# A change to a kernel

A Trainium2 kernel in raw Bass. Each change is traced through the code before it is run; then its result is given, and at the end why.

## The inputs

From the reference program:

~~~python
D_MODEL = 1024
BATCH = 1
SEQ = 256
DEPTH = 2
DEC_BATCH = 1
DEC_SEQ = 1024
PAST_LEN = 512
GRID_W = 64
HEAD_DIM = 64
NA_HEADS = 4
NA_KH = 8
NA_KW = 16
DIFF_HEADS = 4
DIFF_QK_DIM = 32
DIFF_V_DIM = 2 * DIFF_QK_DIM
FNET_GROUPS = 4
FNET_GROUP_DIM = 64
SWA_HEADS = 4
SWA_KV_HEADS = 2
SWA_WINDOW = 128
D_FF = 4 * D_MODEL
Q_BLOCK = 128
ROPE_BASE = 10000.0
NORM_EPS = 1e-6
NEG_INF = -1e30
NA_WIDTH = NA_HEADS * HEAD_DIM
DIFF_QK_WIDTH = DIFF_HEADS * 2 * DIFF_QK_DIM
DIFF_WIDTH = DIFF_HEADS * DIFF_V_DIM
FNET_WIDTH = FNET_GROUPS * FNET_GROUP_DIM
SWA_WIDTH = SWA_HEADS * HEAD_DIM
SWA_KV_WIDTH = SWA_KV_HEADS * HEAD_DIM
MIX_WIDTH = NA_WIDTH + DIFF_WIDTH + FNET_WIDTH + SWA_WIDTH
IN_WIDTH = 3 * NA_WIDTH + 2 * DIFF_QK_WIDTH + DIFF_WIDTH + FNET_WIDTH + SWA_WIDTH + 2 * SWA_KV_WIDTH
kernel_name = 'hybrid_diffusion_prefix_trunk_step'
~~~

The reference program's inputs, by name, type and shape:

~~~text
x_prompt: float32 [1, 256, 1024]
x_sample: float32 [1, 1024, 1024]
cache_na_k: float32 [1, 2, 512, 4, 64]
cache_na_v: float32 [1, 2, 512, 4, 64]
cache_diff_k: float32 [1, 2, 512, 4, 64]
cache_diff_v: float32 [1, 2, 512, 4, 64]
cache_swa_k: float32 [1, 2, 512, 2, 64]
cache_swa_v: float32 [1, 2, 512, 2, 64]
c: float32 [1, 1024]
c_ctx: float32 [1024]
w_ada: float32 [2, 1024, 6144]
b_ada: float32 [2, 6144]
norm1_g: float32 [2, 1024]
norm2_g: float32 [2, 1024]
w_in: float32 [2, 1024, 2304]
na_rpb: float32 [2, 4, 15, 31]
diff_lq1: float32 [2, 32]
diff_lk1: float32 [2, 32]
diff_lq2: float32 [2, 32]
diff_lk2: float32 [2, 32]
diff_subln_g: float32 [2, 64]
w_fourier: float32 [2, 256, 256]
swa_sink: float32 [2, 4]
w_out: float32 [2, 1024, 1024]
w_mlp1: float32 [2, 1024, 4096]
w_mlp2: float32 [2, 4096, 1024]
final_g: float32 [1024]
~~~

## The kernel

This version passes the check below. Parts that the changes do not touch are left out, as marked.

~~~python
import math
from collections import namedtuple
from contextlib import ExitStack
import numpy as np
import concourse.bass as bass
from concourse import mybir
F32 = mybir.dt.float32
F32R = mybir.dt.float32r
ALU = mybir.AluOpType
ACT = mybir.ActivationFunctionType
AX = mybir.AxisListType
P = 128
# ... lines 13 to 159 left out
        at = STEP0[j] - PIECE_LEAD
# ... lines 161 to 330 left out
def trunk(nc, I, O):
    ctx = ExitStack()
    ctx.enter_context(nc.allow_non_contiguous_dma(reason="small vectors are laid over the partitions"))
    def sem(name):
        return ctx.enter_context(nc.semaphore(name))
# ... lines 336 to 442 left out
    q1, q2, k1, k2, vv = [], [], [], [], []
    for s in range(2):
        for lst, nm, shp, dt in ((q1, "q1", [P, TOK], F32R), (q2, "q2", [96, TOK], F32R), (k1, "k1", [P, KEYS], F32R),
                                 (k2, "k2", [96, KEYS], F32R), (vv, "vv", [P, KEYS // P, P], F32)):
# ... lines 447 to 468 left out
        sb.append(a)
    assert off <= C0
    cur["c"] = TMP
    swa_q, swa_k = put("swa_q", [P, 384]), put("swa_k", [P, 384])
    sink_rows = put("sink_rows", [P, 2, P])
    mp = [put(f"mp{i}", [P, 4, 4]) for i in range(2)]
    mcol = [put(f"mcol{i}", [P, 4], F32R) for i in range(2)]
    fc_r, o = at("fc_r", [P, FKT, 256], F32, cur["c"])
    flip, o = at("flip", [P, P], F32, o)
    dft_col, _ = at("dft_col", [P, FKT + 1], F32, o)
    f_col, _ = at("f_col", [P, 2], F32, o + 32)
    cur["c"] += 2 * 640 * 4
    g_neg, _ = at("g_neg", [P, 2, 256], F32, cur["c"])
    junk = put("junk", [P, 2, 384])
    o_raw = [put(f"o_raw{i}", [P, TOK]) for i in range(2)]
    rden = put("rden", [P, TOK])
    den_c, den_1, den_r = put("den_c", [P, TOK // P]), put("den_1", [P, TOK // P]), put("den_r", [P, TOK // P])
    p_sink = put("p_sink", [P, 512])
    sn_t = prob + [p_sink]
    ao_hi = [put(f"ao_hi{i}", [P, 512], F32R) for i in range(NCH)]
    ao_lo = [put(f"ao_lo{i}", [P, 512], F32R) for i in range(NCH)]
    fin_xr = temps[1].xr
    y_nat, _ = at("y_nat", [P, TOK // P, D], F32, W0)
    bank = ctx.enter_context(nc.psum_tensor("bank", [P, 8, 512], F32))
    def scratch(name, shape):
        return nc.dram_tensor(name, shape, F32).ap()
    s_q = {k: scratch(f"s_q{k}", [2, 256, TOK]) for k in "ABD"}
    s_k = {k: scratch(f"s_k{k}", [2, 256 if k != "D" else P, KEYS]) for k in "ABD"}
    s_v = scratch("s_v", [TOK, 1024])
    s_o = scratch("s_o", [2, D, TOK])
    s_den, s_rden = scratch("s_den", [16, TOK]), scratch("s_rden", [16, TOK])
    s_ones = scratch("s_ones", [1, KEYS])
    s_toe = scratch("s_toe", [DEPTH, 4, 2, GRID_W, BR * GRID_W])
    toe_neg, toe_in = sem("toe_neg"), sem("toe_in")
    phase, ones_in = sem("phase"), sem("ones_in")
    seen = sem("seen")
    const_in = sem("const_in")
    xin = [sem(f"xin{i}") for i in range(NCH)]
    late_in, zeroed = sem("late_in"), sem("zeroed")
    cond_rdy, cond_e, cond_d = sem("cond_rdy"), sem("cond_e"), sem("cond_d")
    ada_in = [sem(f"ada_in{i}") for i in range(4)]
    ada_rows, ada_copied, ada_cols, ada_mods = sem("ada_rows"), sem("ada_copied"), sem("ada_cols"), sem("ada_mods")
    half_in, half_used = [sem(f"half_in{i}") for i in range(2)], [sem(f"half_used{i}") for i in range(2)]
    bcol_in = sem("bcol_in")
    nx_in, nx_mac, nx_sum, nx_mods = sem("nx_in"), sem("nx_mac"), sem("nx_sum"), sem("nx_mods")
    xt_full, xt_free = sem("xt_full"), sem("xt_free")
    small_in, small_rdy, mod_rdy = sem("small_in"), sem("small_rdy"), sem("mod_rdy")
    stage_full, whi_rdy, wlo_rdy, w_used = sem("stage_full"), sem("whi_rdy"), sem("wlo_rdy"), sem("w_used")
    n_acc = sem("n_acc")
    n_sq, n_squ, n_std, n_rs, n_t, n_hi, n_lo = (sem("n_sq"), sem("n_squ"), sem("n_std"), sem("n_rs"), sem("n_t"),
                                                 sem("n_hi"), sem("n_lo"))
    z_full = sem("z_full")
    zf_rdy, rp_full, rp_1, rp_2, zr_rdy, zhi_rdy, zlo_rdy = (sem("zf_rdy"), sem("rp_full"), sem("rp_1"), sem("rp_2"),
                                                             sem("zr_rdy"), sem("zhi_rdy"), sem("zlo_rdy"))
    z_out = [sem(f"z_out{i}") for i in range(2)]
    vn_rdy = sem("vn_rdy")
    zv_rdy, xn_rdy, xn_out = sem("zv_rdy"), sem("xn_rdy"), [sem(f"xn_out{i}") for i in range(2)]
    vn_out = [sem(f"vn_out{i}") for i in range(2)]
    rope_in = [sem(f"rope_in{i}") for i in range(2)]
    cache_in = sem("cache_in")
    f_in = sem("f_in")
    f_flip, f_fold = sem("f_flip"), sem("f_fold")
    f_gp, f_g, f_full, f_ev, f_o, f_hi, f_lo = (sem("f_gp"), sem("f_g"), sem("f_full"), sem("f_ev"), sem("f_o"), sem("f_hi"),
                                                sem("f_lo"))
    a_init, a_tab, identr_rdy = sem("a_init"), sem("a_tab"), sem("identr_rdy")
    head_in = [sem(f"head_in{i}") for i in range(2)]
# ... lines 535 to 541 stand in the diff
    den_out, den_in, den_rdy, rden_out, rden_in = (sem("den_out"), sem("den_in"), sem("den_rdy"), sem("rden_out"),
                                                   sem("rden_in"))
    ao_h, ao_l, o_diff = sem("ao_h"), sem("ao_l"), sem("o_diff")
    ao_out = [sem(f"ao_out{i}") for i in range(NCH)]
    den_inv = sem("den_inv")
    sn_sq, sn_full, sn_std, sn_r, sn_o = sem("sn_sq"), sem("sn_full"), sem("sn_std"), sem("sn_r"), sem("sn_o")
    lam_d, lam_e = sem("lam_d"), sem("lam_e")
    o_in = [sem(f"o_in{i}") for i in range(NCH)]
    q_full, q_free = sem("q_full"), sem("q_free")
    p1_full, r_rdy, sqr_rdy, mhi_rdy, mlo_rdy = (sem("p1_full"), sem("r_rdy"), sem("sqr_rdy"), sem("mhi_rdy"),
                                                 sem("mlo_rdy"))
    y_full, y_ev, y_out = sem("y_full"), sem("y_ev"), sem("y_out")
    def pair_index(v, c):
        return (PAIRS.index(v) if v < NV - 1 else NAO // NCH - 1) * NCH + c
    def settle(e):
        e.sem_inc(seen, 1)
    def barrier(e, k):
        settle(e)
        e.drain().then_inc(phase, 1)
        e.wait_ge(phase, 5 * k)
        settle(e)
    SLOT_OUT = [2, 3, 0, 1]
    def unit_slot(n, l=0):
        if n < NU_IN:
            return (n + l) % 3
        if n < NU_IN + NU_OUT:
            return SLOT_OUT[n - NU_IN]
        b, down = divmod(n - NU_IN - NU_OUT, 2)
        return 2 if down else b % 2
    def unit_prev(n):
        if n < NU_IN:
            return max(n - 3, 1) if n >= 3 else None
        if n < NU_IN + NU_OUT + 3:
            return None
        return n - 2 if (n - NU_IN - NU_OUT) % 2 else n - 4
    def hi_unit(pool, l, n, slot, prev):
        pool.wait_ge(stage_full, (l * U_LAYER + n + 1) * 16)
        if prev is not None:
            pool.wait_ge(w_used, l * U_LAYER + prev + 1 + 1)
        settle(pool)
        pool.tensor_scalar(w_hi[slot], stage, 1.0, 0.0, ALU.mult, ALU.add).then_inc(whi_rdy, 1)
    def lo_unit(dve, l, n, slot):
        dve.wait_ge(whi_rdy, l * U_LAYER + n + 1)
        dve.tensor_tensor(w_lo[slot], stage, w_hi[slot].bitcast(F32), ALU.subtract).then_inc(wlo_rdy, 1)
    def load_unit(sp, l, n, src):
        sp.wait_ge(wlo_rdy, l * U_LAYER + n + 1)
        sp.dma_start(stage.rearrange("p (k n) -> p k n", k=src.shape[1]), src).then_inc(stage_full, 16)
    w_in_v = I["w_in"].rearrange("l (k p) n -> l p k n", p=P)
    w_out_v = I["w_out"].rearrange("l (k p) n -> l p k n", p=P)
    w1_v = I["w_mlp1"].rearrange("l (k p) n -> l p k n", p=P)
    w2_v = I["w_mlp2"].rearrange("l (k p) n -> l p k n", p=P)
    w_ada_v = I["w_ada"].rearrange("l (k p) n -> l p k n", p=P)
    def scale_of(nn, k, cd):
        return fin_a[:, k, 0:1] if nn == 2 * DEPTH else mod_a[:, nn % 2, k, cd:cd + 1]
    def shift_of(nn, k, cd):
        return mods[nn // 2][:, 24 * (nn % 2) + k, cd:cd + 1]
    def temps_of(nn):
        return temps[2 if nn == 2 else 1 if nn == 2 * DEPTH else 0]
    ACC = [(nn, c) for nn in range(1, 2 * DEPTH + 1) for c in range(NCH) if nn % 2 == 0 or c < 2]
    def acc0(nn, c):
        return ACC.index((nn, c)) * (KT - 1)
    def sum_bank(nn, c):
        if c == 1 and nn == 2:
            return 3
        return 2 if nn % 2 and c == 0 else 6 + c % 2
    def square_at(act, nn, c, x, k):
# ... lines 608 to 690 left out
    def _(sp):
# ... lines 692 to 717 left out
        for l in range(DEPTH):
# ... lines 719 to 738 left out
            def load_head(v):
# ... lines 740 to 752 left out
                else:
# ... lines 754 to 760 left out
                    sp.dma_start(q2[b][0:64].bitcast(F32), s_q[kind][0, r0:r0 + 64]).then_inc(rest_in[b], 16)
                    sp.dma_start(k2[b][0:64].bitcast(F32), s_k[kind][1, rk:rk + 64]).then_inc(rest_in[b], 16)
            def load_values(v):
                kind, h, half, _, _ = JOBS[v * NCH]
                S, vb = rest_in[v % 2], h % 2
                if half == 0:
# ... lines 767 to 772 left out
                    sp.dma_start(vv[vb][:, 0:8, vs], s_v[0:LAT, c0:c0 + 64].rearrange("(t p) d -> p t d", p=P)
                                 ).then_inc(S, 16)
                    sp.dma_start(vv[vb][:, 8:12, vs], cache[0, l, :, hk].rearrange("(t p) d -> p t d", p=P)
                                 ).then_inc(S, 16)
                    sp.dma_start(vv[vb][:, 12:14, vs], s_v[LAT:TOK, c0:c0 + 64].rearrange("(t p) d -> p t d", p=P)
# ... lines 778 to 908 left out
            for v in range(NV):
# ... lines 910 to 923 left out
                if v == 1:
                    sp.wait_ge(toe_in, (l + 1) * TOE_DMAS * 16)
                    sp.wait_ge(b_init, l * 4 + 4)
# ... lines 927 to 951 left out
            load_unit(sp, l, NU_IN, w_out_v[l, :, :, 0:UW])
            for s in range(NCH):
                sp.wait_ge(ao_out[s], (l + 1) * (NAO // NCH) * 32)
                settle(sp)
            sp.wait_ge(pv_done, (l + 1) * STEPS)
            settle(sp)
            for c, (c0, n) in enumerate(CHUNKS):
                if c == 1:
                    load_unit(sp, l, NU_IN + 1, w_out_v[l, :, :, UW:2 * UW])
                sp.wait_ge(f_o, l * NCH * 2 + (0, 4, 6)[c])
                for part, dst in ((0, h_hi), (1, h_lo)):
                    for k0, k1_ in ((0, 4), (6, 8)):
                        sp.dma_start(dst[:, k0:k1_, c0:c0 + n].bitcast(F32), s_o[part, k0 * P:k1_ * P, c0:c0 + n].rearrange(
                            "(k p) n -> p k n", p=P)).then_inc(o_in[c], 16)
            n0 = NU_IN
            for u in range(2, NU_OUT):
                load_unit(sp, l, n0 + u, w_out_v[l, :, :, u * UW:(u + 1) * UW])
            def load_up(b):
                load_unit(sp, l, NU_IN + NU_OUT + 2 * b, w1_v[l, :, :, bass.ds(b * UW, UW)])
            def load_down(b):
                load_unit(sp, l, NU_IN + NU_OUT + 2 * b + 1, w2_v[l, :, bass.ds(b * 2, 2), :])
            def load_next_mods(b):
                if b:
                    sp.wait_ge(nx_mac, b * 2 * KT)
                else:
                    sp.wait_ge(n_lo, 2 * NCH * KT + CREDIT)
                sp.dma_start(nx_w, w_ada_v[1, :, :, b * NX:(b + 1) * NX]).then_inc(nx_in, 16)
                if b == 2:
                    sp.dma_start(b_col, I["b_ada"][1].rearrange("(j p) -> p j", p=P)).then_inc(bcol_in, 16)
            load_up(0)
            for b in range(NB):
                load_down(b)
                if b + 1 < NB:
                    load_up(b + 1)
                if l == 0:
                    load_next_mods(b)
        for t in range(TOK // P):
            sp.wait_ge(y_ev, y_ev_at(t))
            dst = O["y_sample"][0, t * P:(t + 1) * P] if t < LAT // P else O["y_prompt"][0, t * P - LAT:(t + 1) * P - LAT]
            sp.dma_start(dst, y_nat[:, t]).then_inc(y_out, 16)
        sp.wait_ge(y_out, (TOK // P) * 16)
    SMALL0, SMALL = 0, 8
    @block.gpsimd
    def _(pool):
        pool.sem_inc(mhi_rdy, CREDIT)
        pool.sem_inc(rp_2, CREDIT)
        for l in range(DEPTH):
            if l == 0:
                pool.wait_ge(xt_full, FT)
                hi_unit(pool, l, 0, 0, None)
                hi_unit(pool, l, 1, 1, None)
            def turned(g):
                r = g["ri"]
                pool.wait_ge(zf_rdy, l * NR + r + 1)
                pool.wait_ge(rope_in[r % 2], l * R_USES[r % 2] * 16 + (r // 2 + 1) * 16)
                pool.wait_ge(zr_rdy, l * NR + r + 1)
                pool.tensor_tensor(rp2[r % 2], zf[r % 2], rope_t[r % 2][:, 0], ALU.mult).then_inc(rp_2, 1)
            for g in GROUPS:
                if g["i"] and GROUPS[g["i"] - 1]["form"] == "rope":
                    turned(GROUPS[g["i"] - 1])
                if g.get("first_of_unit") and g["unit"] + 2 < NU_IN:
                    u = g["unit"] + 2
                    if l == 0 and u == 2:
                        pool.wait_ge(half_used[1], NADA - NADA1)
                    elif u == 2:
# ... lines 1017 to 1024 stand in the diff
                raw = o_raw[v % 2][o]
                pool.wait_ge(rden_in, l * NV * 16 + (v + 1) * 16)
                if kind != "B":
                    done = sum(1 for p in PAIRS if p < v) * NCH
                    if done:
                        pool.wait_ge(ao_h, l * NAO + done)
                        pool.wait_ge(ao_l, l * NAO + done)
                    settle(pool)
                    pool.tensor_tensor(o_ad[o], raw, rden[o], ALU.mult).then_inc(o_mul, 1)
                elif half == 0:
                    pool.tensor_tensor(o_b[o, h // 2], raw, rden[o], ALU.mult).then_inc(o_mul, 1)
                else:
                    pool.wait_ge(o_mul, l * NV + v)
                    settle(pool)
                    pool.tensor_tensor(raw, raw, rden[o], ALU.mult).then_inc(o_diff, 1)
                    pool.wait_ge(o_diff, l * 4 + h + 1)
                    pool.tensor_tensor(o_b[o, h // 2], o_b[o, h // 2], raw, ALU.add).then_inc(o_mul, 1)
            for v in range(NV):
                scale(v)
            pool.wait_ge(sn_o, l * 6 + 6)
            pool.wait_ge(ao_l, (l + 1) * NAO)
            for u in range(NU_OUT):
                if u == 1:
                    for s in range(NCH):
                        pool.wait_ge(ao_out[s], (l + 1) * (NAO // NCH) * 32)
                        settle(pool)
                if u == 2:
                    pool.wait_ge(f_o, (l + 1) * NCH * 2)
                n = NU_IN + u
                hi_unit(pool, l, n, unit_slot(n), unit_prev(n))
                if u == 2:
                    add_square(pool, l * 2 + 1, 0, 1)
            for x in range(2, KT):
                add_square(pool, l * 2 + 1, 0, x)
            n = NU_IN + NU_OUT
            for x in range(1, KT):
                add_square(pool, l * 2 + 1, 1, x)
            pool.wait_ge(q_full, l * Q_LAYER + OUT_LAST[2])
            hi_unit(pool, l, n, unit_slot(n), None)
            pool.wait_ge(q_full, l * Q_LAYER + OUT_LAST[0])
            hi_unit(pool, l, n + 1, unit_slot(n + 1), None)
            def hidden(b, bb, c):
                n_ = CHUNKS[c][1]
                for m in range(2):
                    x = b * 6 + (c * 2 + m)
                    buf = (bb * 3 + c) % 2
                    pool.wait_ge(sqr_rdy, l * M_LAYER + x + 1 + CREDIT)
                    pool.wait_ge(q_full, l * Q_LAYER + b * (NCH * KT) + (NU_OUT * NCH * 2 + (c - 1) * KT))
                    settle(pool)
                    pool.tensor_scalar(m_hi[buf][:, m, :n_], m_f[m][:, :n_], 1.0, 0.0, ALU.mult, ALU.add
                                       ).then_inc(mhi_rdy, 1)
            def block_(b, bb, last):
                for c in range(NCH):
                    hidden(b, bb, c)
                    if c == 0 and not last:
                        u = NU_IN + NU_OUT + b * 2 + 2
                        if b == 0:
                            pool.wait_ge(q_full, l * Q_LAYER + OUT_LAST[3])
                        hi_unit(pool, l, u, (bb + 1) % 2, u - 4 if b else None)
                if not last:
                    u = NU_IN + NU_OUT + b * 2 + 3
                    hi_unit(pool, l, u, 2, u - 2)
            for i in range(NB // 2 - 1):
                for bb in range(2):
                    block_(i * 2 + bb, bb, False)
# ... lines 1090 to 1105 left out
    def _(act):
# ... lines 1107 to 1137 left out
        for l in range(DEPTH):
            def upper(g, src):
                s = g["hi"] % 2
                if g["hi"] >= 2:
                    act.wait_ge(z_out[s], l * T_USES[s] * 32 + (g["hi"] // 2) * 32)
                act.activation(z_hi[s][:, :g["n"]], src[:, :g["n"]], ACT.Copy, scale=g.get("scale", 1.0)
                               if g["form"] != "rope" else 1.0).then_inc(zhi_rdy, 1)
            def evacuate(g):
                act.wait_ge(z_full, l * NG + g["i"] + 1)
                src = bank[:, g["i"] % 4]
                if "turn" in g:
                    act.activation(zv[g["xi"] % 2][:, g["turn"]:g["turn"] + g["n"]], src[:, :g["n"]], ACT.Copy
                                   ).then_inc(zv_rdy, 1)
                if g["form"] in ("t", "cache"):
                    upper(g, src)
                elif g["form"] == "rope":
                    r = g["ri"]
                    act.wait_ge(rp_full, l * NR + r + 1)
                    act.wait_ge(rp_2, l * NR + r + 1)
                    act.activation(zf[r % 2], src, ACT.Copy, scale=g["scale"]).then_inc(zf_rdy, 1)
                elif g["form"] == "x":
                    x = g["xi"]
                    if x >= 2:
                        act.wait_ge(xn_out[x % 2], l * X_ALL[x % 2] + X_OUT[x - 2])
                    act.activation(xn[x % 2], src, ACT.Copy).then_inc(xn_rdy, 1)
                elif g["form"] == "n":
                    s = g["ni"] % 2
                    if g["ni"] >= 2:
                        act.wait_ge(vn_out[s], l * N_BYTES[s] + g["stored_before"])
                    act.activation(vn[s], src[:, :UW], ACT.Copy).then_inc(vn_rdy, 1)
                if g["i"] and GROUPS[g["i"] - 1]["form"] == "rope":
                    p = GROUPS[g["i"] - 1]
                    act.wait_ge(zr_rdy, l * NR + p["ri"] + 1 + CREDIT)
                    upper(p, zr[0])
            if l == 0:
                root(act, 0, 2)
                for k in range(KT):
                    upper_norm(act, 0, 0, k)
            for k in range(KT):
                upper_norm(act, l * 2, 1, k)
            for g in GROUPS:
                if g["i"] == 4:
                    if l:
                        root(act, l * 2, 2)
                    for k in range(KT):
                        upper_norm(act, l * 2, 2, k)
                evacuate(g)
                if l == 0 and g["i"] - 1 in ADA_AT:
                    copy_rows(ADA_AT[g["i"] - 1])
                if 2 <= g["i"] < 6:
                    h = g["i"] - 2
                    act.dma_start(s_toe[l, h].rearrange("r c x -> (r c) x"), I["k_neg"]).then_inc(toe_neg, 16)
                x = g["i"] - 8
                if x == 0:
                    act.wait_ge(toe_neg, (l + 1) * 4 * 16)
                if 0 <= x < len(first):
                    expand(*first[x])
                x -= len(first) + 8
                if x == 0:
                    act.wait_ge(toe_in, (l * TOE_DMAS + TOE_FIRST) * 16)
                if 0 <= x < len(second):
                    expand(*second[x])
            barrier(act, l * PHASES + 1)
            act.wait_ge(lam_d, l * 5 + 2)
            act.activation(lam_s[:, 2:4], lam_s[:, 0:2], ACT.Exp).then_inc(lam_e, 1)
# ... lines 1203 to 1209 stand in the diff
                act.activation(dst[r:r + 1, c0:c0 + n], bank[r:r + 1, 7, :n], ACT.Copy, scale=-1.0).then_inc(m_rdy, 1)
            def exponentials(j, i):
                kind = JOBS[j][0]
                _, _, n, tab = key_steps(kind, JOBS[j][3])[i]
                si = STEP0[j] + i
                if si >= NP_RING:
                    act.wait_ge(pv_done, l * STEPS + si - NP_RING + 1)
                if tab is None:
                    act.wait_ge(s2_full, l * STEPS + si + 1)
                    src = bank[:, 2 + si % 3, :n]
                else:
                    a = ADD_INDEX[(j, i)]
                    act.wait_ge(s2_add, l * NADD + a + 1)
                    src = sb[a % 2][:, :n]
                act.activation(prob[si % NP_RING][:, :n], src, ACT.Exp, scale=FS if kind == "B" else 1.0
                               ).then_inc(p_rdy, 1)
            def sink_row(j):
                _, h, _, c, v = JOBS[j]
                c0, n = CHUNKS[c]
                x = D_JOBS.index(j)
                if x:
                    act.wait_ge(pv_done, l * STEPS + STEP0[D_JOBS[x - 1]] + 1)
                act.wait_ge(m_rdy, l * NJ + j + 1)
                act.activation(p_sink[64:65, :n], q2[v % 2][64:65, c0:c0 + n].bitcast(F32), ACT.Exp,
                               bias=sink_c[64:65, h:h + 1]).then_inc(sink_p, 1)
            def upper_out(idx, src, n):
                s = idx % NCH
                if idx >= NCH:
                    act.wait_ge(ao_out[s], l * (NAO // NCH) * 32 + (idx // NCH) * 32)
                act.activation(ao_hi[s][:, :n], src, ACT.Copy).then_inc(ao_h, 1)
            def upper_pair(v, c):
                c0, n = CHUNKS[c]
                act.wait_ge(o_mul, l * NV + v + 1)
                upper_out(pair_index(v, c), o_ad[:, c0:c0 + n], n)
            def take(j):
                c0, n = CHUNKS[JOBS[j][3]]
                v = JOBS[j][4]
                act.wait_ge(pv_done, l * STEPS + STEP0[j + 1])
                if v >= 2:
                    act.wait_ge(o_mul, l * NV + v - 1)
                act.activation(o_raw[v % 2][:, c0:c0 + n], bank[:, 5 + j % 2, :n], ACT.Copy).then_inc(o_free, 1)
            max_row(0)
            for s in range(STEPS + LAG + 1):
                if s < STEPS:
                    j, i = STEP_JOB[s]
                    exponentials(j, i)
                if s in ROW_AT:
                    max_row(ROW_AT.index(s))
                if s < STEPS and i == 0 and JOBS[j][0] == "D":
                    sink_row(j)
                if s in TAKE_AT:
                    take(TAKE_AT.index(s))
                if s in PAIR_AT:
                    upper_pair(*PAIR_AT[s])
            for x in range(2 * NCH):
                c, h2 = divmod(x, 2)
                c0, n = CHUNKS[c]
                act.wait_ge(pv_done, (l + 1) * STEPS)
                act.activation(sn_t[x][:, :n], o_b[:, h2, c0:c0 + n], ACT.Square).then_inc(sn_sq, 1)
            for x in range(2 * NCH):
                n = CHUNKS[x // 2][1]
                act.wait_ge(sn_full, l * 6 + x + 1)
                act.activation(sn_t[x][:, :n], bank[:, x % 2, :n], ACT.Sqrt, bias=eps_c, scale=1.0 / HD).then_inc(sn_std, 1)
            def transformed(x):
                act.wait_ge(f_full, l * 7 + x + 1)
# ... lines 1275 to 1359 left out
    def _(dve):
# ... lines 1361 to 1392 left out
        for l in range(DEPTH):
# ... lines 1394 to 1476 left out
            def piece(j, p):
                kind, h, _, c, v = JOBS[j]
                t, x, _, n, tab = row_pieces(kind, c)[p]
                gi = PIECE0[j] + p
                np_ = len({q[1] for q in row_pieces(kind, c)})
                if p == 0 and j >= 2:
                    dve.wait_ge(m_col, l * NJ + j - 1)
                if kind == "D" and p == 0:
                    nt = CHUNKS[c][1] // P
                    dve.tensor_scalar(mp[j % 2][:, 0:nt, np_], zero8[:, 0:nt], sink_c[:, h:h + 1], None, ALU.add)
                dve.wait_ge(s1_full, l * PIECES + gi + 1)
                src = bank[:, gi % 2, :n]
                if tab is None:
                    dve.tensor_reduce(mp[j % 2][:, t, x:x + 1], src, AX.X, ALU.max).then_inc(s1_max, 1)
                else:
                    if kind == "A":
                        table_ready(bq_in, h)
                    table = (na_q[h % 2] if kind == "A" else swa_q)[:, tab:tab + n]
                    if gi >= 2:
                        dve.wait_ge(s1_max, l * PIECES + gi - 1)
                    settle(dve)
                    dve.tensor_tensor_reduce(junk[:, gi % 2, :n], src, table, 1.0, 3.0 * NEG, ALU.add, ALU.max,
                                             mp[j % 2][:, t, x:x + 1]).then_inc(s1_max, 1)
            def maxima(j):
                kind, _, _, c, _ = JOBS[j]
                nt = CHUNKS[c][1] // P
                np_ = len({q[1] for q in row_pieces(kind, c)}) + (kind == "D")
                dve.wait_ge(s1_max, l * PIECES + PIECE0[j + 1])
                if j >= 2:
                    dve.wait_ge(m_rowp, l * NJ + j - 1)
                dve.tensor_reduce(mcol[j % 2][:, 0:nt], mp[j % 2][:, 0:nt, 0:np_], AX.X, ALU.max).then_inc(m_col, 1)
            def add_bias(j, i):
                kind, h, _, c, _ = JOBS[j]
                _, q0, n, tab = key_steps(kind, c)[i]
                a, si = ADD_INDEX[(j, i)], STEP0[j] + i
                dve.wait_ge(s2_full, l * STEPS + si + 1)
                if kind == "A":
                    table_ready(bk_in, h)
                if a >= 2:
                    pj, pi = ADDS[a - 2]
                    dve.wait_ge(p_rdy, l * STEPS + STEP0[pj] + pi + 1)
                if kind == "D":
                    add = dve.tensor_tensor(sb[a % 2][:, :n], bank[:, 2 + si % 3, :n], swa_k[:, tab:tab + n], ALU.add)
                else:
                    for o, w, col in bias_segments(c, tab, q0, n):
                        add = dve.tensor_tensor(sb[a % 2][:, o:o + w], bank[:, 2 + si % 3, o:o + w],
                                                na_k[h % 2][:, col:col + w], ALU.add)
                add.then_inc(s2_add, 1)
            def invert(v):
                dve.wait_ge(den_in, l * NV * 16 + (v + 1) * 16)
                if v:
                    dve.wait_ge(rden_out, l * NV * 16 + v * 16)
                if JOBS[v * NCH][2] == 0:
                    dve.reciprocal(den_r, den_c).then_inc(den_rdy, 1)
                else:
                    dve.reciprocal(den_1, den_c).then_inc(den_inv, 1)
                    dve.wait_ge(den_inv, l * 4 + JOBS[v * NCH][1] + 1)
                    dve.tensor_scalar(den_r, den_1, lam_s[:, 5:6], None, ALU.mult).then_inc(den_rdy, 1)
            def lower_out(idx, src, n):
                dve.wait_ge(ao_h, l * NAO + idx + 1)
                dve.tensor_tensor(ao_lo[idx % NCH][:, :n], src, ao_hi[idx % NCH][:, :n].bitcast(F32), ALU.subtract
                                  ).then_inc(ao_l, 1)
            def lower_pair(v, c):
                c0, n = CHUNKS[c]
                lower_out(pair_index(v, c), o_ad[:, c0:c0 + n], n)
            for g in range(FIRST_PIECES):
# ... lines 1543 to 1553 stand in the diff
            dve.tensor_scalar(lam_s[:, 6:7], lam_i, -1.0, 1.0, ALU.mult, ALU.add).then_inc(lam_d, 1)
            dve.wait_ge(lam_d, l * 5 + 4)
            dve.tensor_tensor(lam_s[:, 5:6], lam_s[:, 4:5], lam_i, ALU.subtract)
            dve.tensor_tensor(sub_g[:, 1:2], sub_g[:, 0:1], lam_s[:, 6:7], ALU.mult).then_inc(lam_d, 1)
            dve.wait_ge(lam_d, l * 5 + 5)
            for s in range(STEPS + LAG + 1):
                if s < STEPS:
                    if STEP_JOB[s] in ADD_INDEX:
                        add_bias(*STEP_JOB[s])
                    for g in SLOT_PIECES[s]:
                        piece(*PIECE_JOB[g])
                        if g + 1 in PIECE0:
                            maxima(PIECE_JOB[g][0])
                if s in RECIP_AT:
                    invert(RECIP_AT.index(s))
                if s - 1 in PAIR_AT:
                    lower_pair(*PAIR_AT[s - 1])
            for t in range(FKT):
                rev = bank[:, 2 + t // 2, (1 - t % 2) * 256:(2 - t % 2) * 256]
                dve.wait_ge(f_flip, l * 2 + 2)
                dve.tensor_tensor(fc_e[:, t], fc_n[:, t], rev, ALU.add).then_inc(f_fold, 1)
                dve.tensor_tensor(fc_r[:, t], fc_n[:, t], rev, ALU.subtract).then_inc(f_fold, 1)
            for m in range(2):
                dve.wait_ge(f_gp, l + 1)
                dve.tensor_copy(g_cs[:, m], bank[:, m].rearrange("p (s n) -> p s n", s=2)).then_inc(f_g, 1)
                dve.tensor_scalar(g_neg[:, m], bank[:, m, 256:512], -1.0, None, ALU.mult).then_inc(f_g, 1)
            for x in range(2 * NCH):
                c, h2 = divmod(x, 2)
                c0, n = CHUNKS[c]
                dve.wait_ge(sn_std, l * 6 + x + 1)
                if x == 2:
                    invert(NV - 1)
                dve.reciprocal(sb[x % 2][:, :n], sn_t[x][:, :n]).then_inc(sn_r, 1)
                dve.wait_ge(sn_r, l * 6 + x + 1)
                dve.scalar_tensor_tensor(out=sn_t[x][:, :n], in0=o_b[:, h2, c0:c0 + n], scalar=sub_g[:, 1:2],
                                         in1=sb[x % 2][:, :n], op0=ALU.mult, op1=ALU.mult).then_inc(sn_o, 1)
                lower_out(NAO - NCH * 3 + x, sn_t[x][:, :n], n)
            for c in range(NCH):
                lower_pair(NV - 1, c)
            def lower_fourier(c):
                c0, n = CHUNKS[c]
                for m in range(2):
                    dve.wait_ge(f_hi, (l * NCH + c) * 2 + m + 1)
                    dve.tensor_tensor(h_lo[:, 4 + m, c0:c0 + n], bank[:, (0 if c == 1 else 6) + m, :n],
                                      h_hi[:, 4 + m, c0:c0 + n].bitcast(F32), ALU.subtract).then_inc(f_lo, 1)
            lo_unit(dve, l, NU_IN, unit_slot(NU_IN))
            for c in range(NCH):
                lower_fourier(c)
            def residual(l, gate, q, bk, k, c):
                c0, n = CHUNKS[c]
                cd = 1 if c == 2 else 0
                dve.wait_ge(q_full, q + 1)
                x = xT[:, k, c0:c0 + n]
                dve.scalar_tensor_tensor(out=x, in0=bank[:, bk, :n], scalar=mods[l][:, gate + k, cd:cd + 1], in1=x,
                                         op0=ALU.mult, op1=ALU.add).then_inc(q_free, 1)
            nn = l * 2 + 1
            n0 = NU_IN + NU_OUT
            for u in range(1, NU_OUT):
                lo_unit(dve, l, NU_IN + u, unit_slot(NU_IN + u))
                if u < NU_OUT - 1:
                    for q in range(2 * u - 2, 2 * u):
                        c, u_, m = OUT_GROUPS[q]
                        residual(l, 16, l * Q_LAYER + q, 4 + q % 2, 2 * u_ + m, c)
            for q in range(2 * (NU_OUT - 2), len(OUT_GROUPS)):
                c, u, m = OUT_GROUPS[q]
                residual(l, 16, l * Q_LAYER + q, 4 + q % 2, 2 * u + m, c)
# ... lines 1620 to 1717 left out
    def _(pe):
# ... lines 1719 to 1773 left out
        for l in range(DEPTH):
# ... lines 1775 to 1842 left out
                if g["unit"] == 0 and g["m"] == 0:
                    pe.wait_ge(n_lo, (l * 2 * NCH + g["c"] + 1) * KT + CREDIT)
                if l and g["i"] == 2:
                    sum_all(pe, l * 2, 2)
                if l and g["i"] == 3:
                    pe.wait_ge(n_std, l * 2 * NCH + 2 + CREDIT)
                if l and g["i"] == 8:
                    next_mods(NB - 1)
                in_group(g)
                if GROUPS[g["i"] - 1]["form"] == "rope":
                    swapped(GROUPS[g["i"] - 1])
            barrier(pe, l * PHASES + 1)
            def piece(j, p):
                kind, _, _, c, v = JOBS[j]
                t, _, key0, n, _ = row_pieces(kind, c)[p]
                gi = PIECE0[j] + p
                if c == 0 and p == 0:
                    pe.wait_ge(head_in[v % 2], l * HEAD_ALL[v % 2] + HEAD_IN[v])
                if gi >= 2:
                    pe.wait_ge(s1_max, l * PIECES + gi - 1)
                q0 = CHUNKS[c][0] + t * P
                rows = 96 if kind == "B" else P
                pe.matmul(bank[:, gi % 2, :n], q1[v % 2][0:rows, q0:q0 + P], k1[v % 2][0:rows, key0:key0 + n],
                          start=True, stop=True).then_inc(s1_full, 1)
            def max_row(j):
                c = JOBS[j][3]
                pe.wait_ge(m_col, l * NJ + j + 1)
                if j:
                    pe.wait_ge(m_rdy, l * NJ + j)
                for t in range(CHUNKS[c][1] // P):
                    mm = pe.matmul(bank[:, 7, t * P:(t + 1) * P], mcol[j % 2][:, t:t + 1].to_broadcast([P, P]), ident_r,
                                   start=True, stop=True)
                mm.then_inc(m_rowp, 1)
            def scores(j, i):
                kind, _, _, c, v = JOBS[j]
                key0, q0, n, _ = key_steps(kind, c)[i]
                si = STEP0[j] + i
                if i == 0:
                    pe.wait_ge(m_rdy, l * NJ + j + 1)
                    pe.wait_ge(rest_in[v % 2], l * REST_ALL[v % 2] + REST_IN[v])
                if si >= 3:
                    pe.wait_ge(p_rdy, l * STEPS + si - 2)
                q = slice(CHUNKS[c][0] + q0, CHUNKS[c][0] + q0 + n)
                k = slice(key0, key0 + P)
                out = bank[:, 2 + si % 3, :n]
                b = v % 2
                if kind == "B":
                    mm = pe.matmul(out, k1[b][0:97, k], q1[b][0:97, q], start=True, stop=True)
                else:
                    pe.matmul(out, k1[b][:, k], q1[b][:, q], start=True, stop=False)
                    mm = pe.matmul(out, k2[b][:, k], q2[b][:, q], start=False, stop=True)
                mm.then_inc(s2_full, 1)
            def values(j, i):
                kind, h, _, c, v = JOBS[j]
                steps = key_steps(kind, c)
                key0, q0, n, _ = steps[i]
                si = STEP0[j] + i
                ob = bank[:, 5 + j % 2]
                if i == 0 and j >= 2:
                    pe.wait_ge(o_free, l * NJ + j - 1)
                if i == 0 and kind == "D":
                    d = sum(1 for x in JOBS[:j] if x[0] == "D")
                    pe.wait_ge(sink_p, l * 4 * NCH + d + 1)
                    nn = CHUNKS[c][1]
                    if d == 0:
# ... lines 1908 to 1914 stand in the diff
            for g in range(FIRST_PIECES):
                piece(*PIECE_JOB[g])
            max_row(0)
            for s in range(STEPS + LAG):
                if s < STEPS:
                    scores(*STEP_JOB[s])
                    for g in SLOT_PIECES[s]:
                        piece(*PIECE_JOB[g])
                    if s in ROW_AT:
                        max_row(ROW_AT.index(s))
                if s >= LAG:
                    values(*STEP_JOB[s - LAG])
            pe.wait_ge(s1_max, (l + 1) * PIECES)
            pe.wait_ge(f_in, (l + 1) * F_DMAS * 16)
            for t in range(2):
                pe.matmul(bank[:, 2 + t], flip, fc_r[:, FKT - 2 - 2 * t:FKT - 2 * t].rearrange("p t n -> p (t n)"), start=True, stop=True
                          ).then_inc(f_flip, 1)
            for m in range(2):
                for s in range(2):
                    mm = pe.matmul(bank[:, m, s * 256:(s + 1) * 256], dft_ch[:, s], w_f[:, m], start=True, stop=True)
            mm.then_inc(f_gp, 1)
            for x in range(2 * NCH):
                n = CHUNKS[x // 2][1]
                pe.wait_ge(sn_sq, l * 6 + x + 1)
                pe.wait_ge(f_g, (l + 1) * 4)
                if x >= 2:
                    pe.wait_ge(sn_std, l * 6 + x - 1)
                pe.matmul(bank[:, x % 2, :n], headsum, sn_t[x][:, :n], start=True, stop=True).then_inc(sn_full, 1)
            pe.wait_ge(o_free, (l + 1) * NJ)
            pe.wait_ge(f_fold, (l + 1) * 8)
            for m in range(2):
                f = slice(m * P, (m + 1) * P)
                for cs, src in ((0, fc_e), (1, fc_r)):
                    for kt in range(FKT):
                        mm = pe.matmul(bank[:, 2 + m * 2 + cs], src[:, kt, f], dft_t[:, cs, kt], start=(kt == 0),
                                       stop=(cs == 1 and kt == FKT - 1))
                    if cs == 0:
                        mm = pe.matmul(bank[:, 2 + m * 2], fc_h[0:1, f], dft_t[0:1, 1, 0], start=False, stop=True)
                    mm.then_inc(f_full, 1)
            pe.wait_ge(sn_std, (l + 1) * 6)
            for m in range(2):
                f = slice(m * P, (m + 1) * P)
                for kt in range(FKT):
                    pe.matmul(bank[:, m, 0:1], fc_e[:, kt, f], dft_col[:, kt:kt + 1], start=(kt == 0), stop=False)
                pe.matmul(bank[:, m, 0:1], fc_h[0:1, f], dft_col[0:1, FKT:FKT + 1], start=False, stop=True).then_inc(f_full, 1)
            def mixed(out, m2, table, first_half):
                for x in range(4):
                    m, s = divmod(x, 2)
                    g = g_cs[:, m, s] if first_half or s == 0 else g_neg[:, m]
                    mm = pe.matmul(out, g[:, m2 * P:(m2 + 1) * P], table(x), start=(x == 0), stop=(x == 3))
                return mm
            pe.wait_ge(f_ev, l * 10 + 4)
            for m2 in range(2):
                mixed(bank[:, 6 + m2], m2, lambda x: f_ab[x][:, 0:HALF], True).then_inc(f_o, 1)
            for x in range(4):
                m, cs = divmod(x, 2)
                for kt in range(SEQ // P):
                    mm = pe.matmul(bank[:, 2 + x, :SEQ], fc_x[:, kt, m * P:(m + 1) * P], dft_x[:, cs, kt], start=(kt == 0),
                                   stop=(kt == SEQ // P - 1))
                if x == 3:
                    mm.then_inc(f_full, 1)
            pe.wait_ge(f_ev, l * 10 + 6)
            for m2 in range(2):
                mixed(bank[:, m2, 1:HALF], m2, lambda x: f_ab[x][:, HALF - 1:0:-1], False)
                for m in range(2):
                    mm = pe.matmul(bank[:, m2, 0:1], g_cs[:, m, 0, m2 * P:(m2 + 1) * P], f_col[:, m:m + 1], start=(m == 0),
# ... lines 1981 to 2088 left out
    I = {n: nc.dram_tensor("in_" + n, a.shape, F32, kind="ExternalInput").ap() for n, a in arrays.items()}
# ... lines 2090 to 2093 left out
~~~

## The check

Each version is built for the chip and then run in the instruction-level simulator with its race detector on. The run must end, and the outputs must be finite and agree with the reference within bounds. A version can fail by a data race, a semaphore race, a deadlock, NaN or inf, wrong values, a read of memory that it has not written, or a refusal by the build. The simulator fills memory that was never written with NaN and refuses most reads of bytes that still belong to an earlier tile.

## Change 1, to the kernel above

~~~diff
--- before.py
+++ after.py
@@ -535,7 +535,7 @@
     rest_in = [sem(f"rest_in{i}") for i in range(2)]
     bq_in = [sem(f"bq_in{i}") for i in range(2)]
     bk_in = [sem(f"bk_in{i}") for i in range(2)]
-    b_init = sem("b_init")
+    b_init, v_init = sem("b_init"), sem("v_init")
     s1_full, s1_max, m_col, m_rowp, m_rdy = sem("s1_full"), sem("s1_max"), sem("m_col"), sem("m_rowp"), sem("m_rdy")
     s2_full, s2_add, p_rdy, pv_done = sem("s2_full"), sem("s2_add"), sem("p_rdy"), sem("pv_done")
     sink_p, o_mul, o_free = sem("sink_p"), sem("o_mul"), sem("o_free")
@@ -1017,8 +1017,17 @@
                         pool.wait_ge(n_lo, l * (2 * NCH * KT) + (NCH * KT + CREDIT))
                     hi_unit(pool, l, u, unit_slot(u, l), unit_prev(u))
             barrier(pool, l * PHASES + 1)
+            pool.memset(vv[0][:, :, 64:128], 1.0).then_inc(v_init, 1)
             for tab in na_q + na_k:
                 pool.memset(tab, NEG).then_inc(b_init, 1)
+            pool.memset(vv[1][:, :, 0:64], 1.0).then_inc(a_init, 1)
+            for b in range(2):
+                pool.wait_ge(a_init, l * 6 + 2 * b + 1)
+                pool.memset(q2[b][64:96].bitcast(F32), 0.0).then_inc(a_init, 1)
+                pool.wait_ge(a_init, l * 6 + 2 * b + 2)
+                pool.memset(k2[b][64:96].bitcast(F32), 1.0).then_inc(a_init, 1)
+            pool.wait_ge(a_init, l * 6 + 5)
+            pool.memset(p_sink, 0.0).then_inc(a_init, 1)
             def scale(v):
                 kind, h, half, _, _ = JOBS[v * NCH]
                 o = slice(64 * (h % 2), 64 * (h % 2) + 64)
@@ -1203,7 +1212,7 @@
             def max_row(j):
                 kind, _, _, c, v = JOBS[j]
                 if kind != "B" and JOBS[j - 1][0] == "B":
-                    act.wait_ge(a_init, l + 1)
+                    act.wait_ge(a_init, l * 6 + 6)
                 c0, n = CHUNKS[c]
                 r, dst = (96, q1[v % 2]) if kind == "B" else (64, q2[v % 2])
                 act.wait_ge(m_rowp, l * NJ + j + 1)
@@ -1543,11 +1552,6 @@
                 piece(*PIECE_JOB[g])
                 if PIECE_JOB[g][1] == n_pieces(PIECE_JOB[g][0]) - 1:
                     maxima(PIECE_JOB[g][0])
-            for b in range(2):
-                dve.memset(q2[b][64:96].bitcast(F32), 0.0)
-                dve.memset(k2[b][64:96].bitcast(F32), 1.0)
-                dve.memset(vv[b][:, :, 64 * (1 - b):64 * (1 - b) + 64], 1.0)
-            dve.memset(p_sink, 0.0).then_inc(a_init, 1)
             dve.wait_ge(lam_e, l + 1)
             dve.wait_ge(a_tab, l * 80 + 80)
             dve.tensor_tensor(lam_s[:, 4:5], lam_s[:, 3:4], lam_s[:, 2:3], ALU.subtract).then_inc(lam_d, 1)
@@ -1908,7 +1912,9 @@
                         pe.wait_ge(a_tab, l * 80 + 80)
                     pe.matmul(ob[:, :nn], sink_rows[:, h % 2], p_sink[:, :nn], start=True, stop=False)
                 if si == 0:
-                    pe.wait_ge(a_init, l + 1)
+                    pe.wait_ge(v_init, l + 1)
+                if v == 2 and c == 0 and i == 0:
+                    pe.wait_ge(a_init, l * 6 + 6)
                 pe.wait_ge(p_rdy, l * STEPS + si + 1)
                 pe.matmul(ob[:, q0:q0 + n], vv[h % 2][:, key0 // P], prob[si % NP_RING][:, :n],
                           start=(i == 0 and kind != "D"), stop=(i == len(steps) - 1)).then_inc(pv_done, 1)
~~~

### Trace

1. The hunks, in order.
 - Hunk 1 adds one semaphore, `v_init`.
 - Hunk 2 (Pool, after `barrier(pool, l * PHASES + 1)`) adds memsets. They cover `vv[0]` columns 64:128 (`v_init` +1), `vv[1]` columns 0:64, rows 64:96 of `q2[b]` and `k2[b]`, and `p_sink` (all `a_init`). The four table memsets on `b_init` now stand between the two `vv` memsets.
 - Hunk 3 (ACT, `max_row`) changes the threshold from `l + 1` to `l * 6 + 6`.
 - Hunk 4 (DVE) removes seven memsets and the single `a_init` increment.
 - Hunk 5 (PE, `values`) waits `v_init >= l + 1` at `si == 0`, and `a_init >= l * 6 + 6` at `v == 2, c == 0, i == 0`.

2. Do the same bytes get the same values? Old DVE loop, b=0: `vv[0][:, :, 64:128]`; b=1: `vv[1][:, :, 0:64]`. The new lines name the same two slices with 1.0. `q2[b][64:96]` gets 0.0, `k2[b][64:96]` gets 1.0 and `p_sink` gets 0.0, as before. All seven old memsets have a counterpart.

3. `a_init` count for l=0. `vv[1]` brings 1. At b=0 the wait is 0+0+1=1, and `q2[0]` brings 2. The wait for 2 precedes `k2[0]`, which brings 3. At b=1 the wait is 3, and `q2[1]` brings 4. The wait for 4 precedes `k2[1]`, which brings 5. The wait for 5 precedes `p_sink`, which brings 6. For l=1 the waits are 7, 8, 9, 10, 11 and the final value is 12. Consumers want `l * 6 + 6`, so 6 and 12. The old threshold `l + 1` matched one increment per layer, so no other increment of `a_init` is hidden in the omitted lines of a passing kernel.

4. Can different increments meet a wait on `a_init`? The Trainium skill says that consecutive Pool instructions do not form a barrier between Q7 cores, and that a wait on the completion semaphore does. Each memset here waits for the previous increment before it issues, so value 6 implies all six writes landed. At most one increment is in flight at each threshold. `v_init` has one increment per layer and one threshold. `b_init` still gets four increments per layer, and SP waits for all four with `l * 4 + 4`. No ambiguity appears.

5. Do layer 1 increments overtake layer 0 waits? Layer 1 memsets follow `barrier(pool, PHASES + 1)`. PE and ACT reach their side of that barrier only after all layer 0 waits in program order. That question closes on `e.wait_ge(phase, 5 * k)`.

6. Which buffer does PE read before `v == 2`? `values` reads `vv[h % 2]`. The first wait covers only `vv[0]`. If v=1 had h=1, `vv[1]` would be read with no order. The `JOBS` table is left out, but printed code constrains it. `max_row` waits on `a_init` only when a non-B job follows a B job. A non-B job 0 would look at `JOBS[-1]`. The last view is not B, because `lower_pair(NV - 1, c)` and `pair_index` treat `NV - 1` as an `o_ad` pair. Then no wait would guard `q2`/`k2` for job 0 in the passing version. So v=0 is kind B.

7. What is v=1? In `scale`, the half 1 branch waits `o_mul >= l * NV + v`, and reads `raw` plus `o_b[o, h // 2]` written by half 0. `load_values` loads B values at `half == 0`, so both halves share them. `o_diff >= l * 4 + h + 1` makes B heads run 0, 1, 2, 3. The natural reading is v=0: B head 0 half 0; v=1: B head 0 half 1. Both use `vv[0]`. The `half == 0` wait form does not by itself prove that the halves are adjacent, so a small doubt stays. From v=2 on, the six-count wait covers `vv[1]`.

8. Is the `v == 2` wait reached before the first v=2 read? `values` runs its jobs in step order; c=0, i=0 is the first of view 2. The wait stands before the matmul on `vv[h % 2]`. PE waits in order, so all later views inherit it.

9. `k2` and `q2` rows 64:96. PE `piece` reads only `q1`, `k1`. B scores use `k1[b][0:97]`, `q1[b][0:97]`. The first reader of `k2` is a non-B `scores`, which waits `m_rdy >= l * NJ + j + 1`. ACT raises that after `a_init >= l * 6 + 6` on the first transition from B. The same wait orders the ACT write of row 64 of `q2` after the memset of rows 64:96; otherwise the negated maximum would be overwritten by zero. SP loads touch rows 0:64, disjoint from 64:96.

10. `p_sink`. ACT writes row 64 in `sink_row`, after `max_row` of a D job, itself after the B-to-other transition. PE reads `p_sink` after `sink_p`. The memset is count 6, which the ACT wait includes. Every path closes.

11. `vv` loads by SP write `vs` columns while Pool fills the other 64 columns. For `vv[0]` the constants are 64:128 and for `vv[1]` 0:64. If `vs` is the head's own half, as `o = slice(64 * (h % 2), ...)` implies, the bytes are disjoint. The old DVE memset of `vv[0]` was equally unordered with the first load of `vv[0]`.

12. The memsets now start earlier. Before, DVE reached them after `FIRST_PIECES` maxima, hence after `s1_full` and `head_in`, thus after the store DMAs whose data `load_head` reads back. Could a store such as the `z_out` ones still be reading bytes that `vv`, `q2`, `k2` or `p_sink` alias? `e.drain()` on SP, which issues these stores, is not a DMA completion. The SP lines before its barrier and the low allocations are left out. The one printed hint is that Pool already ran `pool.memset(tab, NEG)` at this place right after the barrier. That shows something for the tables only, not for the seven buffers. This remains open, a possible data race and not a shown one.

13. Layer 1 reuse by engines: layer 0 readers of `vv`, `q2`, `k2`, `p_sink` (also `sn_t[5]`) finish before their engines drain at the next barrier. That closes for engines.

14. Deadlock? Pool's new waits are only on its own previous memsets. ACT and PE wait on Pool, which reaches count 6 with no input from them after the barrier. `scale(0)` comes later and waits for `rden_in`. No cycle.

15. Removed DVE lines: the following `lam_e` and `a_tab` waits stay. No DVE instruction read those buffers in reliance on its own memsets: `sn_t[5]` is rewritten by ACT squares first, after `pv_done >= (l + 1) * STEPS`.

16. Legality: all targets are SBUF, `[64:96]` was already a legal slice and F32R is written through `bitcast(F32)` as before. Pool memset is a listed operation. One extra semaphore is far from certain to matter; the total cannot be formed from the printed lines.

17. Weighing. The counts close, and each printed consumer is ordered. The riskiest new access is PE's read of `vv[1]`, closed by the `v == 2` wait before its first use. What stays open is the earlier start against store DMAs on aliased bytes (step 12) and, slightly, the order of `JOBS`. The printed code favours a clean run.

Verdict before the run: it passes the check (chance of passing: 77 in 100).

### Result

The version passed the check. It also gave the right result on a Trainium2 chip.

## Why change 1 passed

A near version failed with a data race:

~~~text
RaceCondition: Serialization hazard (Pool instruction with Q7 core 4 writing SBUF partitions 64-79 then Pool instruction with Q7 core 0 writing SBUF partitions 64-79): the earlier instruction is Pool instruction #34 and engine Pool is only synchronized with Pool instructions through #28 when the current instruction issues; two Q7 cores both reading, or both writing, the same 16 SBUF partitions at the same time can corrupt data and hang the Pool engine (seen on trn2 hardware). Make the Pool engine wait for the earlier instruction's completion before it issues the current one.
Earlier instruction:
[cut]
~~~

From that version to this one:

~~~diff
--- before.py
+++ after.py
@@ -1021,8 +1021,11 @@
             for tab in na_q + na_k:
                 pool.memset(tab, NEG).then_inc(b_init, 1)
-            pool.memset(vv[1][:, :, 0:64], 1.0)
+            pool.memset(vv[1][:, :, 0:64], 1.0).then_inc(a_init, 1)
             for b in range(2):
-                pool.memset(q2[b][64:96].bitcast(F32), 0.0)
-                pool.memset(k2[b][64:96].bitcast(F32), 1.0)
+                pool.wait_ge(a_init, l * 6 + 2 * b + 1)
+                pool.memset(q2[b][64:96].bitcast(F32), 0.0).then_inc(a_init, 1)
+                pool.wait_ge(a_init, l * 6 + 2 * b + 2)
+                pool.memset(k2[b][64:96].bitcast(F32), 1.0).then_inc(a_init, 1)
+            pool.wait_ge(a_init, l * 6 + 5)
             pool.memset(p_sink, 0.0).then_inc(a_init, 1)
             def scale(v):
@@ -1210,5 +1213,5 @@
                 kind, _, _, c, v = JOBS[j]
                 if kind != "B" and JOBS[j - 1][0] == "B":
-                    act.wait_ge(a_init, l + 1)
+                    act.wait_ge(a_init, l * 6 + 6)
                 c0, n = CHUNKS[c]
                 r, dst = (96, q1[v % 2]) if kind == "B" else (64, q2[v % 2])
@@ -1912,5 +1915,5 @@
                     pe.wait_ge(v_init, l + 1)
                 if v == 2 and c == 0 and i == 0:
-                    pe.wait_ge(a_init, l + 1)
+                    pe.wait_ge(a_init, l * 6 + 6)
                 pe.wait_ge(p_rdy, l * STEPS + si + 1)
                 pe.matmul(ob[:, q0:q0 + n], vv[h % 2][:, key0 // P], prob[si % NP_RING][:, :n],
~~~

The easiest place to break is the run of Pool memsets with different start partitions. `vv[1][:, :, 0:64]` starts at partition 0, so Q7 core 4 writes partitions 64-79. `q2[b][64:96]` starts at 64, so core 0 writes those same partitions. Consecutive Pool instructions are no barrier between cores (the Trainium skill, GPSIMD Engine Reference); the rule that two cores must not write the same 16 partitions together comes from the message.

The near version had no wait between them and failed. The part of its message that is printed names no operands. Instruction #34 is likely the `vv[1]` memset: six memsets after the barrier, counted on from #28, end there. `pool.wait_ge(a_init, l * 6 + 2 * b + 1)` at b=0 closes this pair. `pool.wait_ge(a_init, l * 6 + 5)` closes the reverse one, `k2[1][64:96]` before `p_sink`, which starts at 0. Between `q2` and `k2` both starts are 64, so the same cores write the same partitions.

With six increments per layer, a consumer that waits for all six must want `l * 6 + 6`. The old `l + 1` would be met in layer 0 by the `vv[1]` memset alone (not run). ACT's wait keeps its row 64 write of `q2` behind the zero fill, and PE's wait at `v == 2` covers `vv[1]`.

The trace in hindsight. The forecast was right. Steps 3 and 4 decided it: the count to 6 and 12, and the waits between Pool memsets. Step 4 has one false phrase, "Each memset here waits for the previous increment": of the six on `a_init`, five wait and `vv[1]` does not. Its conclusion on value 6 stands. No step noticed that operands starting at 64 move the cores, which is why the first and last waits matter. Steps 6 and 7 inferred the left-out `JOBS`; step 11 guessed `vs`; steps 13 and 15 took `sn_t[5]` for `p_sink`, though the ring length is left out. The pass shows that the race detector found nothing for step 12's store DMAs or step 7's job order; the chip result was also right.

To carry over. If those waits add increments to a shared semaphore, recount every consumer's threshold.
